# A change to a kernel

A Trainium2 kernel in Tile. Each change is traced through the code before it is run; then its result is given, and at the end why.

## The inputs

From the reference program:

~~~python
D_MODEL = 1024
BATCH = 1
SEQ = 512
DEPTH = 1
D_MIX = D_MODEL
ATT_WIDTH = D_MIX // 2
SSM_WIDTH = D_MIX - ATT_WIDTH
ATT_HEAD_DIM = 64
ATT_V_DIM = 2 * ATT_HEAD_DIM
ATT_HEADS = ATT_WIDTH // ATT_V_DIM
Q_BLOCK = 128
SSM_GROUP = 16
SSM_GROUPS = SSM_WIDTH // SSM_GROUP
SSM_STATE = 64
DT_MIN = 1e-3
DT_MAX = 1e-1
D_FF = 2816
D_IN = 3 * ATT_WIDTH + SSM_WIDTH
EPS = 1e-6
kernel_name = "hybrid_diffattn_s5_macaron_layer"
~~~

The reference program's inputs, by name, type and shape:

~~~text
x: float32 [1, 512, 1024]
ff1_pre_g: float32 [1, 1024]
ff1_w_gate: float32 [1, 1024, 2816]
ff1_w_up: float32 [1, 1024, 2816]
ff1_w_down: float32 [1, 2816, 1024]
ff1_post_g: float32 [1, 1024]
mix_pre_g: float32 [1, 1024]
w_in: float32 [1, 1024, 2048]
lambda_q1: float32 [1, 64]
lambda_k1: float32 [1, 64]
lambda_q2: float32 [1, 64]
lambda_k2: float32 [1, 64]
attn_subln_g: float32 [1, 128]
ssm_a_re: float32 [1, 32, 64]
ssm_a_im: float32 [1, 32, 64]
ssm_log_dt: float32 [1, 32]
ssm_b_re: float32 [1, 32, 64, 16]
ssm_b_im: float32 [1, 32, 64, 16]
ssm_c_re: float32 [1, 32, 16, 64]
ssm_c_im: float32 [1, 32, 16, 64]
ssm_d: float32 [1, 512]
ssm_w_glu: float32 [1, 512, 512]
ssm_b_glu: float32 [1, 512]
ssm_norm_g: float32 [1, 512]
w_out: float32 [1, 1024, 1024]
mix_post_g: float32 [1, 1024]
ff2_pre_g: float32 [1, 1024]
ff2_w_gate: float32 [1, 1024, 2816]
ff2_w_up: float32 [1, 1024, 2816]
ff2_w_down: float32 [1, 2816, 1024]
ff2_post_g: float32 [1, 1024]
~~~

## The kernel

This version passes the check below.

~~~python
from contextlib import ExitStack
import concourse.bass as bass
import concourse.tile as tile
from concourse import mybir
from concourse.masks import make_causal_mask, make_identity
from concourse._compat import with_exitstack
F32 = mybir.dt.float32
F32R = mybir.dt.float32r
BF16 = mybir.dt.bfloat16
I32 = mybir.dt.int32
AF = mybir.ActivationFunctionType
ALU = mybir.AluOpType
AX = mybir.AxisListType
P = 128
SEQ, DM, FF = 512, 1024, 2816
NT = SEQ // P
KD = DM // P
NF = FF // P
HEADS, HD, VD = 4, 64, 128
GROUPS, STATE, CH = 32, 64, 16
SW = GROUPS * CH
GP = GROUPS // 2
TC = 8
NC = SEQ // TC
EPS = 1e-6
LAM_INIT = 0.2
MASK = -1e30
DELAY = 3000
PSLOTS = 8
@with_exitstack
def hybrid_layer(
    ctx: ExitStack,
    tc: tile.TileContext,
    x, ff1_pre_g, ff1_w_gate, ff1_w_up, ff1_w_down, ff1_post_g,
    mix_pre_g, w_in, lambda_q1, lambda_k1, lambda_q2, lambda_k2, attn_subln_g,
    ssm_a_re, ssm_a_im, ssm_log_dt, ssm_b_re, ssm_b_im, ssm_c_re, ssm_c_im,
    ssm_d, ssm_w_glu, ssm_b_glu, ssm_norm_g, w_out, mix_post_g,
    ff2_pre_g, ff2_w_gate, ff2_w_up, ff2_w_down, ff2_post_g,
    out,
):
    nc = tc.nc
    act, dve, pool, pe, sp = nc.scalar, nc.vector, nc.gpsimd, nc.tensor, nc.sync
    const = ctx.enter_context(tc.tile_pool(name="const", bufs=1))
    ring = ctx.enter_context(tc.tile_pool(name="ring", bufs=4))
    heap = ctx.enter_context(tc.tile_pool(name="heap", bufs=15))
    gains = ctx.enter_context(tc.tile_pool(name="gains", bufs=2))
    tmp = ctx.enter_context(tc.tile_pool(name="tmp", bufs=6))
    small = ctx.enter_context(tc.tile_pool(name="small", bufs=1))
    psum = ctx.enter_context(tc.tile_pool(name="psum", bufs=4, space=bass.MemoryType.PSUM))
    dram = ctx.enter_context(tc.tile_pool(name="dram", bufs=1, space=bass.MemoryType.DRAM))
    def page(shape, dtype=F32, name="page"):
        return heap.tile(shape, dtype, tag="page", name=name)
    def scratch(shape, dtype=F32, name="scratch"):
        return tmp.tile(shape, dtype, tag="scratch", name=name)
    def tiny(n, name="tiny", bufs=None, dtype=F32):
        return small.tile([P, n], dtype, tag=f"{name}{n}", name=name, bufs=bufs)
    def bank(tag="m", name="bank"):
        return psum.tile([P, 512], F32, tag=tag, name=name)
    ident = const.tile([P, P], F32, name="ident")
    make_identity(nc, ident)
    identb = const.tile([P, P], BF16, name="identb")
    pool.tensor_copy(identb, ident)
    cmask = const.tile([P, P], BF16, name="cmask")
    make_causal_mask(nc, cmask, MASK)
    mhalf = const.tile([P, 1], F32, name="mhalf")
    pool.memset(mhalf, -0.5)
    x_sb = [const.tile([P, DM], F32, name=f"x{t}") for t in range(NT)]
    for t in range(NT):
        act.dma_start(out=x_sb[t], in_=x[0, t * P:(t + 1) * P, :])
    def gain_row(g, n, name):
        tl = gains.tile([P, n], F32, tag="gain", name=name)
        pool.dma_start(out=tl, in_=g[0:1, 0:n].broadcast_to([P, n]))
        return tl
    def split(raw, wh, wl):
        act.copy(wh, raw)
        dve.tensor_tensor(wl, raw, wh.bitcast(F32), ALU.subtract)
    def weights(src, shape):
        raw = ring.tile(shape, F32, tag="raw", name="raw", bufs=3)
        sp.dma_start(out=raw, in_=src)
        wh = ring.tile(shape, F32R, tag="wh", name="wh")
        wl = ring.tile(shape, F32R, tag="wl", name="wl")
        split(raw, wh, wl)
        return wh, wl
    def mm3(ps, a, b, start, stop):
        pe.matmul(ps, a[0], b[0], start=start, stop=False)
        pe.matmul(ps, a[0], b[1], start=False, stop=False)
        pe.matmul(ps, a[1], b[0], start=False, stop=stop)
    def rsqrt_of(parts, eps):
        r = tiny(1, "rinv", bufs=8)
        if len(parts) == 2:
            s = tiny(1, "ssum", bufs=8)
            pool.tensor_tensor(s, parts[0], parts[1], ALU.add)
        else:
            s = parts[0]
        pool.tensor_scalar(r, s, eps, None, ALU.add)
        pool.tensor_tensor(r, r, mhalf, ALU.pow)
        return r
    def sum_sq(src, scale):
        junk = scratch(list(src.shape), BF16, "junk")
        s = tiny(1, "ss", bufs=12)
        act.activation(junk, src, AF.Square, scale=scale, accum_out=s)
        return s
    class Normed:
        def __init__(self, gain):
            self.g = gain_row(gain, DM, "pre_g")
            self.hi = [page([P, 4, SEQ], F32R, "xn_hi") for _ in range(2)]
            self.lo = [page([P, 4, SEQ], F32R, "xn_lo") for _ in range(2)]
        def tile(self, t):
            xt = x_sb[t]
            ss = [sum_sq(xt[:, h * 512:(h + 1) * 512], 1.0 / 32) for h in range(2)]
            r = rsqrt_of(ss, EPS)
            for h in range(2):
                xs = scratch([P, 512], F32, "xs")
                cs = slice(h * 512, (h + 1) * 512)
                dve.scalar_tensor_tensor(xs, xt[:, cs], r, self.g[:, cs], ALU.mult, ALU.mult)
                ps = bank(name="ps_xn")
                for k in range(4):
                    pe.transpose(ps[:, k * P:(k + 1) * P], xs[:, k * P:(k + 1) * P], ident)
                pv = ps.rearrange("p (k t) -> p k t", k=4)
                hi = self.hi[h][:, :, t * P:(t + 1) * P]
                act.copy(hi, pv)
                dve.tensor_tensor(self.lo[h][:, :, t * P:(t + 1) * P], pv, hi.bitcast(F32), ALU.subtract)
        def get(self, k, a=0, b=SEQ):
            return self.hi[k // 4][:, k % 4, a:b], self.lo[k // 4][:, k % 4, a:b]
    def col_weights(w, c0):
        return weights(w[0, :, c0:c0 + P].rearrange("(k p) c -> p k c", p=P), [P, KD, P])
    def col_mm(ps, w, xn, a, b):
        for k in range(KD):
            mm3(ps[:, a:b], (w[0][:, k, :], w[1][:, k, :]), xn.get(k, a, b), k == 0, k == KD - 1)
    def row_products(lhs, w, nf, c0, last, done, hooks={}):
        acc = [bank("acc", "acc") for _ in range(NT)]
        units = {}
        def rhs(f):
            if f // 2 not in units:
                src = w[0, (f // 2) * 256:(f // 2) * 256 + 256, c0:c0 + 512]
                units[f // 2] = weights(src.rearrange("(f p) c -> p f c", p=P), [P, 2, 512])
            u = units[f // 2]
            return u[0][:, f % 2, :], u[1][:, f % 2, :]
        def step(f, t):
            hi, lo = lhs(f)
            ts = slice(t * P, (t + 1) * P)
            mm3(acc[t], (hi[:, ts], lo[:, ts]), rhs(f), f == 0, f == nf - 1)
        for f in range(nf - last):
            for t in range(NT):
                step(f, t)
            if f in hooks:
                hooks[f]()
        for t in range(NT):
            for f in range(nf - last, nf):
                step(f, t)
            done(t, acc[t])
    def out_block(lhs, w, nf, last, gain, half, finished, hooks={}):
        g = gain_row(gain, DM, "post_g")
        keep = page([P, NT, 512], F32, "half0")
        ss0 = {}
        sc, eps = (1.0 / 16, 4 * EPS) if half else (1.0 / 32, EPS)
        def done0(t, ps):
            ss0[t] = sum_sq(ps, sc)
            dve.tensor_tensor(keep[:, t, :], ps, g[:, 0:512], ALU.mult)
        def done1(t, ps):
            ss1 = sum_sq(ps, sc)
            r = rsqrt_of([ss0[t], ss1], eps)
            h1 = scratch([P, 512], F32, "h1")
            dve.tensor_tensor(h1, ps, g[:, 512:1024], ALU.mult)
            dve.scalar_tensor_tensor(x_sb[t][:, 0:512], keep[:, t, :], r, x_sb[t][:, 0:512], ALU.mult, ALU.add)
            dve.scalar_tensor_tensor(x_sb[t][:, 512:1024], h1, r, x_sb[t][:, 512:1024], ALU.mult, ALU.add)
            finished(t)
        row_products(lhs, w, nf, 0, last, done0)
        row_products(lhs, w, nf, 512, last, done1, hooks)
    def gate_up(xn, w_gate, w_up, hooks={}):
        h = {}
        def finish(f, ps_g, ps_u):
            if f % 2 == 0:
                h[f // 2] = page([P, 2, 2, SEQ], F32R, "h")
            sg = scratch([P, SEQ], F32, "sg")
            act.activation(sg, ps_g, AF.Silu)
            hf = scratch([P, SEQ], F32, "hf")
            dve.tensor_tensor(hf, sg, ps_u, ALU.mult)
            hi, lo = h[f // 2][:, f % 2, 0, :], h[f // 2][:, f % 2, 1, :]
            act.copy(hi, hf)
            dve.tensor_tensor(lo, hf, hi.bitcast(F32), ALU.subtract)
        lead = 2
        first = []
        for f in range(lead):
            for w in (w_gate, w_up):
                first.append((bank("acc", "ps_gu"), col_weights(w, f * P)))
        for a, b in ((0, 256), (256, 512)):
            for ps, wu in first:
                col_mm(ps, wu, xn, a, b)
        for f in range(lead):
            finish(f, first[2 * f][0], first[2 * f + 1][0])
        for f in range(lead, NF):
            pair = []
            for w in (w_gate, w_up):
                ps = bank("acc", "ps_gu")
                col_mm(ps, col_weights(w, f * P), xn, 0, SEQ)
                pair.append(ps)
            finish(f, *pair)
            if f in hooks:
                hooks[f]()
        return lambda f: (h[f // 2][:, f % 2, 0, :], h[f // 2][:, f % 2, 1, :])
    def horner(z, coefs, n, name):
        acc = tiny(n, name)
        dve.tensor_scalar(acc, z, coefs[0], coefs[1], ALU.mult, ALU.add)
        for c in coefs[2:]:
            dve.tensor_tensor(acc, acc, z, ALU.mult)
            dve.tensor_scalar(acc, acc, c, None, ALU.add)
        return acc
    MAGIC = 12582912.0
    def round_to_int(z, scale, n):
        k = tiny(n, "rk")
        dve.tensor_scalar(k, z, scale, None, ALU.mult)
        dve.tensor_scalar(k, k, MAGIC, None, ALU.add)
        dve.tensor_scalar(k, k, MAGIC, None, ALU.subtract)
        return k
    def reduced(z, k, parts, n):
        r = tiny(n, "rr")
        src = z
        for c in parts:
            dve.scalar_tensor_tensor(r, k, -c, src, ALU.mult, ALU.add)
            src = r
        return r
    def exp_rows(o, z, n):
        y = tiny(n, "ey")
        dve.tensor_scalar(y, z, 175.0, -174.0, ALU.min, ALU.max)
        dve.tensor_scalar(y, y, 0.5, None, ALU.mult)
        k = round_to_int(y, 1.4426950408889634, n)
        r = reduced(y, k, (0.693359375, -2.12194440e-4), n)
        p = horner(r, (1.9875691500e-4, 1.3981999507e-3, 8.3334519073e-3, 4.1665795894e-2,
                       1.6666665459e-1, 5.0000001201e-1), n, "ep")
        dve.tensor_tensor(p, p, r, ALU.mult)
        dve.tensor_tensor(p, p, r, ALU.mult)
        dve.tensor_tensor(p, p, r, ALU.add)
        dve.tensor_scalar(p, p, 1.0, None, ALU.add)
        ki = tiny(n, "eki", dtype=I32)
        dve.tensor_scalar(k, k, 127.0, None, ALU.add)
        dve.tensor_copy(ki, k)
        dve.tensor_single_scalar(ki, ki, 23, ALU.logical_shift_left)
        dve.tensor_tensor(p, p, ki.bitcast(F32), ALU.mult)
        dve.tensor_tensor(o, p, p, ALU.mult)
    def sincos_rows(s_out, c_out, z, n):
        k = round_to_int(z, 0.6366197723675814, n)
        r = reduced(z, k, (1.5703125, 4.837512969970703125e-4, 7.5497899548918821e-8), n)
        z2 = tiny(n, "z2")
        dve.tensor_tensor(z2, r, r, ALU.mult)
        s = horner(z2, (-1.9515295891e-4, 8.3321608736e-3, -1.6666654611e-1), n, "sp")
        dve.tensor_tensor(s, s, z2, ALU.mult)
        dve.tensor_tensor(s, s, r, ALU.mult)
        dve.tensor_tensor(s, s, r, ALU.add)
        c = horner(z2, (2.443315711809948e-5, -1.388731625493765e-3, 4.166664568298827e-2), n, "cp")
        dve.tensor_tensor(c, c, z2, ALU.mult)
        dve.tensor_scalar(c, c, -0.5, None, ALU.add)
        dve.tensor_tensor(c, c, z2, ALU.mult)
        dve.tensor_scalar(c, c, 1.0, None, ALU.add)
        ki = tiny(n, "ski", bufs=2, dtype=I32)
        dve.tensor_copy(ki, k)
        kn = tiny(n, "ski", bufs=2, dtype=I32)
        dve.tensor_single_scalar(kn, ki, 1, ALU.add)
        def bits(src, b, scale, add):
            m = tiny(n, "skm", bufs=1, dtype=I32)
            dve.tensor_single_scalar(m, src, b, ALU.bitwise_and)
            f = tiny(n, "skf", bufs=4)
            dve.tensor_copy(f, m)
            dve.tensor_scalar(f, f, scale, add, ALU.mult, ALU.add)
            return f
        odd = bits(ki, 1, 1.0, 0.0)
        even = bits(ki, 1, -1.0, 1.0)
        ssign = bits(ki, 2, -1.0, 1.0)
        csign = bits(kn, 2, -1.0, 1.0)
        for dst, a, b, sg in ((s_out, s, c, ssign), (c_out, c, s, csign)):
            t1 = tiny(n, "st", bufs=2)
            t2 = tiny(n, "st", bufs=2)
            dve.tensor_tensor(t1, a, even, ALU.mult)
            dve.tensor_tensor(t2, b, odd, ALU.mult)
            dve.tensor_tensor(t1, t1, t2, ALU.add)
            dve.tensor_tensor(dst, t1, sg, ALU.mult)
    def cmul_rows(o, a, b):
        t = tiny(2 * GP, "cm_t").rearrange("p (r g) -> p r g", r=2)
        u = tiny(2 * GP, "cm_u").rearrange("p (r g) -> p r g", r=2)
        dve.tensor_tensor(t, a, b[:, 0:1, :].broadcast_to([P, 2, GP]), ALU.mult)
        dve.tensor_tensor(u, a, b[:, 1:2, :].broadcast_to([P, 2, GP]), ALU.mult)
        dve.tensor_tensor(o[:, 0, :], t[:, 0, :], u[:, 1, :], ALU.subtract)
        dve.tensor_tensor(o[:, 1, :], t[:, 1, :], u[:, 0, :], ALU.add)
    def cmul_wide(o_re, o_im, a_re, a_im, f, g0, ng, inner):
        fr = f[:, 0, g0:g0 + ng].unsqueeze(2).broadcast_to([P, ng, inner])
        fi = f[:, 1, g0:g0 + ng].unsqueeze(2).broadcast_to([P, ng, inner])
        t = [pslot([P, ng, inner], F32, "cw") for _ in range(2)]
        dve.tensor_tensor(t[0], a_re, fr, ALU.mult)
        pool.tensor_tensor(t[1], a_im, fi, ALU.mult)
        dve.tensor_tensor(o_re, t[0], t[1], ALU.subtract)
        t = [pslot([P, ng, inner], F32, "cw") for _ in range(2)]
        dve.tensor_tensor(t[0], a_re, fi, ALU.mult)
        pool.tensor_tensor(t[1], a_im, fr, ALU.mult)
        dve.tensor_tensor(o_im, t[0], t[1], ALU.add)
    class Ssm:
        pass
    S = Ssm()
    slots = []
    def pslot(shape, dtype=F32, name=""):
        if not slots:
            for _ in range(PSLOTS // 4):
                pg = page([P, 4, 512], F32, "pslots")
                slots.extend(pg[:, j, :] for j in range(4))
        sl = slots[len(slots) and pslot.n % len(slots)]
        pslot.n += 1
        n = 1
        for d in shape[1:]:
            n *= d
        sl = sl[0:shape[0], 0:n]
        if len(shape) == 3:
            sl = sl.rearrange("p (a b) -> p a b", a=shape[1])
        if len(shape) == 4:
            sl = sl.rearrange("p (a b c) -> p a b c", a=shape[1], b=shape[2])
        return sl
    pslot.n = 0
    def ssm_small():
        rows = pslot([GP, 3, P], F32, "ssm_rows")
        sp.dma_start(out=rows[:, 0, :], in_=ssm_a_re[0].rearrange("(g two) p -> g (two p)", two=2))
        sp.dma_start(out=rows[:, 1, :], in_=ssm_a_im[0].rearrange("(g two) p -> g (two p)", two=2))
        ldt = const.tile([GP, 2], F32, name="ldt")
        sp.dma_start(out=ldt, in_=ssm_log_dt[0].rearrange("(g two) -> g two", two=2))
        dve.tensor_copy(rows[:, 2, :].rearrange("g (two p) -> g two p", two=2),
                        ldt.unsqueeze(2).broadcast_to([GP, 2, STATE]))
        lamv = pslot([P, 4, HD], F32, "lamv")
        for i, v in enumerate((lambda_q1, lambda_k1, lambda_q2, lambda_k2)):
            pool.dma_start(out=lamv[:, i, :], in_=v[0:1, :].broadcast_to([P, HD]))
        ps = bank(name="ps_par")
        for i in range(3):
            pe.transpose(ps[:, i * GP:(i + 1) * GP], rows[:, i, :], ident[0:GP, 0:GP])
        lam = const.tile([P, 2, GP], F32, name="lam")
        dve.tensor_copy(lam, ps[:, 0:2 * GP].rearrange("p (r g) -> p r g", r=2))
        args = const.tile([P, GP + 2], F32, name="exp_args")
        dve.tensor_copy(args[:, 0:GP], ps[:, 2 * GP:3 * GP])
        lp = pslot([P, 2, HD], F32, "lamp")
        dve.tensor_tensor(lp, lamv[:, 0:4:2, :], lamv[:, 1:4:2, :], ALU.mult)
        dve.tensor_reduce(args[:, GP:GP + 2], lp, AX.X, ALU.add)
        ex = const.tile([P, GP + 2], F32, name="exp_vals")
        exp_rows(ex, args, GP + 2)
        dt = ex[:, 0:GP]
        S.coef = const.tile([P, 2], F32, name="coef")
        pool.memset(S.coef[:, 0:1], 1.0)
        dve.tensor_tensor(S.coef[:, 1:2], ex[:, GP + 1:GP + 2], ex[:, GP:GP + 1], ALU.subtract)
        dve.tensor_scalar(S.coef[:, 1:2], S.coef[:, 1:2], -LAM_INIT, None, ALU.add)
        zr, zi = tiny(GP, "zr"), tiny(GP, "zi")
        dve.tensor_tensor(zr, lam[:, 0, :], dt, ALU.mult)
        dve.tensor_tensor(zi, lam[:, 1, :], dt, ALU.mult)
        mag = const.tile([P, GP], F32, name="mag")
        exp_rows(mag, zr, GP)
        ph = [const.tile([P, 2, GP], F32, name=f"phase{i}") for i in range(10)]
        sincos_rows(ph[0][:, 1, :], ph[0][:, 0, :], zi, GP)
        a = [const.tile([P, 2, GP], F32, name=f"a{i}") for i in range(3)]
        dve.tensor_tensor(a[0], ph[0], mag.unsqueeze(1).broadcast_to([P, 2, GP]), ALU.mult)
        for i in range(2):
            cmul_rows(a[i + 1], a[i], a[i])
        for i in range(9):
            cmul_rows(ph[i + 1], ph[i], ph[i])
        r8 = const.tile([P, GP], F32, name="r8")
        dve.tensor_tensor(r8, mag, mag, ALU.mult)
        dve.tensor_tensor(r8, r8, r8, ALU.mult)
        dve.tensor_tensor(r8, r8, r8, ALU.mult)
        den = tiny(GP, "den")
        d2 = tiny(GP, "d2")
        dve.tensor_tensor(den, lam[:, 0, :], lam[:, 0, :], ALU.mult)
        dve.tensor_tensor(d2, lam[:, 1, :], lam[:, 1, :], ALU.mult)
        dve.tensor_tensor(den, den, d2, ALU.add)
        dve.reciprocal(den, den)
        num = const.tile([P, 2, GP], F32, name="num")
        dve.tensor_copy(num, a[0])
        dve.tensor_scalar(num[:, 0, :], num[:, 0, :], -1.0, None, ALU.add)
        cl = const.tile([P, 2, GP], F32, name="conj_lam")
        dve.tensor_tensor(cl, lam, den.unsqueeze(1).broadcast_to([P, 2, GP]), ALU.mult)
        dve.tensor_scalar(cl[:, 1, :], cl[:, 1, :], -1.0, None, ALU.mult)
        fac = const.tile([P, 2, GP], F32, name="bfac")
        cmul_rows(fac, num, cl)
        S.a, S.ph, S.r8, S.fac = a, ph, r8, fac
        drow = pslot([GROUPS, CH], F32, "drow")
        sp.dma_start(out=drow, in_=ssm_d[0].rearrange("(g h) -> g h", h=CH))
        psd = bank(name="ps_d")
        pe.transpose(psd[0:CH, 0:GROUPS], drow, ident[0:GROUPS, 0:GROUPS])
        dcol = const.tile([CH, GROUPS], F32, name="dcol")
        dve.tensor_copy(dcol, psd[0:CH, 0:GROUPS])
        S.dcol = dcol
    def ssm_tables():
        cs = page([P, 2, GP, NC], F32, "phases")
        pool.memset(cs[:, 0, :, 0:1], 1.0)
        pool.memset(cs[:, 1, :, 0:1], 0.0)
        n = 1
        i = 3
        while n < NC:
            for g0 in range(0, GP, 8):
                gs = slice(g0, g0 + 8)
                cmul_wide(cs[:, 0, gs, n:2 * n], cs[:, 1, gs, n:2 * n],
                          cs[:, 0, gs, 0:n], cs[:, 1, gs, 0:n], S.ph[i], g0, 8, n)
            n *= 2
            i += 1
        S.cs_d = dram.tile([P, 2 * GP * NC], F32, name="cs_d")
        S.im_d = dram.tile([P, 4, 1024], F32, name="im_d")
        S.om_d = dram.tile([P, 4, 1024], F32, name="om_d")
        sp.dma_start(out=S.cs_d, in_=cs.rearrange("p r g c -> p (r g c)"))
        bt = pslot([P, 2, GP, CH], F32, "bt")
        sp.dma_start(out=bt[:, 0], in_=ssm_b_re[0].rearrange("(g two) p h -> (two p) g h", two=2))
        sp.dma_start(out=bt[:, 1], in_=ssm_b_im[0].rearrange("(g two) p h -> (two p) g h", two=2))
        prep = page([P, 4, 512], F32, "prep")
        bb = prep[:, 0, :].rearrange("p (r g h) -> p r g h", r=2, g=GP)
        c0 = prep[:, 1, :].rearrange("p (r g h) -> p r g h", r=2, g=GP)
        b2 = prep[:, 2, :].rearrange("p (g h) -> p g h", h=CH)
        c2 = prep[:, 3, :].rearrange("p (g h) -> p g h", h=CH)
        cmul_wide(bb[:, 0], bb[:, 1], bt[:, 0], bt[:, 1], S.fac, 0, GP, CH)
        for ri, c in enumerate((ssm_c_re, ssm_c_im)):
            ct = pslot([P, 4, 2, STATE], F32, "ct")
            for dup in range(2):
                sp.dma_start(out=ct[:, :, dup, :], in_=c[0].rearrange("(q g) h p -> (g h) q p", q=4))
            psc = bank(name="ps_c")
            for q in range(4):
                pe.transpose(psc[:, q * P:(q + 1) * P], ct[:, q].rearrange("p d s -> p (d s)"), ident)
            pv = psc.rearrange("p (g two h) -> p two g h", two=2, h=CH)
            for two in range(2):
                rows = slice(two * 64, two * 64 + 64)
                dve.tensor_copy(c0[rows, ri], pv[rows, two])
        for two in range(2):
            rows = slice(two * 64, two * 64 + 64)
            dve.tensor_copy(b2[0:64, two::2, :], bb[rows, 0])
            dve.tensor_copy(b2[64:128, two::2, :], bb[rows, 1])
            dve.tensor_copy(c2[0:64, two::2, :], c0[rows, 0])
            dve.tensor_scalar(c2[64:128, two::2, :], c0[rows, 1], -1.0, None, ALU.mult)
        S.prep = (bb, b2, c0, c2)
        S.kd = kd = dram.tile([CH, GROUPS, 112 + P], F32, name="kd")
        zt = pslot([CH, 112], F32, "zt")
        pool.memset(zt, 0.0)
        for q in range(4):
            sp.dma_start(out=kd[:, q * 8:q * 8 + 8, 0:112], in_=zt.unsqueeze(1).broadcast_to([CH, 8, 112]))
    def ssm_maps(blk):
        if True:
            bb, b2, c0, c2 = S.prep
            kd = S.kd
            g0 = blk * 4
            itca = page([P, 2, 2, 4, TC, CH], F32, "itca")
            it = itca[:, 0]
            dve.tensor_copy(it[:, :, :, 7, :], bb[:, :, g0:g0 + 4, :])
            m, i = 1, 0
            while m < TC:
                iv = it.rearrange("p r g t h -> p r g (t h)")
                src = slice((TC - m) * CH, TC * CH)
                dst = slice((TC - 2 * m) * CH, (TC - m) * CH)
                cmul_wide(iv[:, 0, :, dst], iv[:, 1, :, dst], iv[:, 0, :, src], iv[:, 1, :, src],
                          S.a[i], g0, 4, m * CH)
                m *= 2
                i += 1
            imom = page([P, 2, 1024], F32, "imom")
            imv = imom[:, 0, :].rearrange("p (r g s) -> p r g s", r=2, g=4)
            for ri in range(2):
                ps = bank(name="ps_it")
                for g in range(4):
                    pe.transpose(ps[:, g * P:(g + 1) * P], it[:, ri, g].rearrange("p t h -> p (t h)"), ident)
                act.copy(imv[:, ri], ps.rearrange("p (g s) -> p g s", g=4))
            ca = itca[:, 1]
            cv = ca.rearrange("p r g t h -> p r g (t h)")
            cmul_wide(ca[:, 0, :, 0, :], ca[:, 1, :, 0, :], c0[:, 0, g0:g0 + 4, :], c0[:, 1, g0:g0 + 4, :],
                      S.a[0], g0, 4, CH)
            m, i = 1, 0
            while m < TC:
                src = slice(0, m * CH)
                dst = slice(m * CH, 2 * m * CH)
                cmul_wide(cv[:, 0, :, dst], cv[:, 1, :, dst], cv[:, 0, :, src], cv[:, 1, :, src],
                          S.a[i], g0, 4, m * CH)
                m *= 2
                i += 1
            om = imom[:, 1, :].rearrange("p (g s) -> p g s", g=8)
            for two in range(2):
                rows = slice(two * 64, two * 64 + 64)
                dve.tensor_copy(om[0:64, two::2, :], cv[rows, 0])
                dve.tensor_scalar(om[64:128, two::2, :], cv[rows, 1], -1.0, None, ALU.mult)
            for q in range(2):
                ksb = pslot([CH, 4, P], F32, "ksb")
                gs = slice(blk * 8 + q * 4, blk * 8 + q * 4 + 4)
                ps = bank(name="ps_k")
                for g in range(4):
                    gg = blk * 8 + q * 4 + g
                    pe.matmul(ps[0:CH, g * P:g * P + CH], b2[:, gg, :], c2[:, gg, :],
                              start=(g == 0), stop=False, skip_group_check=True)
                    pe.matmul(ps[0:CH, g * P + CH:(g + 1) * P], b2[:, gg, :], om[:, q * 4 + g, 0:112],
                              start=False, stop=(g == 3), skip_group_check=True)
                act.copy(ksb, ps[0:CH].rearrange("p (g s) -> p g s", g=4))
                dd = pslot([CH, 4, CH], F32, "dd")
                pool.tensor_tensor(dd, S.dcol[:, gs].unsqueeze(2).broadcast_to([CH, 4, CH]),
                                   ident[0:CH, 0:CH].unsqueeze(1).broadcast_to([CH, 4, CH]), ALU.mult)
                pool.tensor_tensor(ksb[:, :, 0:CH], ksb[:, :, 0:CH], dd, ALU.add)
                sp.dma_start(out=kd[:, gs, 112:112 + P], in_=ksb)
            sp.dma_start(out=S.im_d[:, blk, :], in_=imom[:, 0, :])
            sp.dma_start(out=S.om_d[:, blk, :], in_=imom[:, 1, :])
    def ssm_load_states():
        S.cs = page([P, 2, GP, NC], F32, "phases")
        sp.dma_start(out=S.cs.rearrange("p r g c -> p (r g c)"), in_=S.cs_d)
        S.im = []
        for j in range(2):
            t = page([P, 2, 1024], F32, "im")
            sp.dma_start(out=t, in_=S.im_d[:, 2 * j:2 * j + 2, :])
            S.im += [t[:, 0], t[:, 1]]
    def ssm_load_outputs():
        S.mm, S.om = [], []
        for j in range(2):
            t = page([P, 2, 1024], F32, "om")
            sp.dma_start(out=t, in_=S.om_d[:, 2 * j:2 * j + 2, :])
            S.om += [t[:, 0], t[:, 1]]
            t = page([P, 2, 1024], F32, "mm")
            tv = t.rearrange("p b (g s) -> p (b g) s", s=P)
            for tau in range(TC):
                sp.dma_start(out=tv[tau * CH:(tau + 1) * CH],
                             in_=S.kd[:, j * 16:j * 16 + 16, 112 - 16 * tau:240 - 16 * tau])
            S.mm += [t[:, 0], t[:, 1]]
    ud = dram.tile([SW, SEQ], F32, name="ud")
    def ssm_project(xn):
        units = [(bank("acc", "ps_u"), col_weights(w_in, 1536 + j * P)) for j in range(4)]
        for a, b in ((0, 256), (256, 512)):
            for ps, wu in units:
                col_mm(ps, wu, xn, a, b)
        for j, (ps, _) in enumerate(units):
            ut = scratch([P, TC, NC], F32, "ut")
            act.copy(ut, ps.rearrange("p (c t) -> p t c", t=TC))
            act.dma_start(out=ud[j * P:(j + 1) * P, :], in_=ut.rearrange("p t c -> p (t c)"))
        S.u = page([P, GROUPS, NC], F32, "u")
        for hf in range(2):
            src = ud[hf * 256:(hf + 1) * 256, :].rearrange("(g h) (t c) -> t h g c", h=CH, t=TC)
            for tau in range(TC):
                sp.dma_start(out=S.u[tau * CH:(tau + 1) * CH, hf * 16:hf * 16 + 16, :], in_=src[tau])
        S.g = page([P, 4, SW], F32, "g")
        S.x = {}
    def ssm_states(blk):
        imv = S.im[blk].rearrange("p (r g s) -> p r g s", r=2, g=4)
        ps = bank(name="ps_s")
        pv = ps.rearrange("p (r gc) -> p r gc", r=2)
        for g in range(4):
            for two in range(2):
                for ri in range(2):
                    pe.matmul(pv[two * 64:two * 64 + 64, ri, g * NC:(g + 1) * NC],
                              imv[:, ri, g, two * 64:two * 64 + 64], S.u[:, blk * 8 + g * 2 + two, :],
                              start=True, stop=True, skip_group_check=True)
        gs = slice(blk * 4, blk * 4 + 4)
        cos = S.cs[:, 0, gs, :].rearrange("p g c -> p (g c)").unsqueeze(1).broadcast_to([P, 2, 256])
        sin = S.cs[:, 1, gs, :].rearrange("p g c -> p (g c)").unsqueeze(1).broadcast_to([P, 2, 256])
        tcos = scratch([P, 2, 256], F32, "tcos")
        tsin = scratch([P, 2, 256], F32, "tsin")
        dve.tensor_tensor(tcos, pv, cos, ALU.mult)
        dve.tensor_tensor(tsin, pv, sin, ALU.mult)
        z = scratch([P, 2, 256], F32, "z")
        pool.tensor_tensor(z[:, 0], tcos[:, 0], tsin[:, 1], ALU.add)
        pool.tensor_tensor(z[:, 1], tcos[:, 1], tsin[:, 0], ALU.subtract)
        w = scratch([P, 2, 256], F32, "w")
        for ri in range(2):
            for g in range(4):
                cs = slice(g * NC, (g + 1) * NC)
                dve.tensor_tensor_scan(w[:, ri, cs], S.r8[:, blk * 4 + g:blk * 4 + g + 1].broadcast_to([P, NC]),
                                       z[:, ri, cs], 0.0, ALU.mult, ALU.add)
        wcos = scratch([P, 2, 256], F32, "wcos")
        wsin = scratch([P, 2, 256], F32, "wsin")
        dve.tensor_tensor(wcos, w, cos, ALU.mult)
        pool.tensor_tensor(wsin, w, sin, ALU.mult)
        xt = scratch([P, 8, NC], F32, "xt")
        pool.memset(xt[:, :, 0:1], 0.0)
        v = lambda tl, ri, rows: tl[rows, ri, :].rearrange("p (g c) -> p g c", g=4)[:, :, 0:NC - 1]
        for two in range(2):
            rows = slice(two * 64, two * 64 + 64)
            dve.tensor_tensor(xt[0:64, two::2, 1:NC], v(wcos, 0, rows), v(wsin, 1, rows), ALU.subtract)
            dve.tensor_tensor(xt[64:128, two::2, 1:NC], v(wcos, 1, rows), v(wsin, 0, rows), ALU.add)
        S.x[blk] = xt
    def ssm_outputs(blk):
        mm = S.mm[blk].rearrange("p (g i par h) -> p g par i h", g=8, i=4, par=2)
        om = S.om[blk].rearrange("p (g i par h) -> p g par i h", g=8, i=4, par=2)
        ps = bank(name="ps_y")
        for par in range(2):
            for g in range(8):
                o = ps[par * 64:par * 64 + 64, g * 64:(g + 1) * 64]
                pe.matmul(o, S.u[:, blk * 8 + g, :], mm[:, g, par], start=(g == 0), stop=False, skip_group_check=True)
                pe.matmul(o, S.x[blk][:, g, :], om[:, g, par], start=False, stop=(g == 7), skip_group_check=True)
        act.activation(S.g[:, :, blk * P:(blk + 1) * P].rearrange("p i (g h) -> p i g h", h=CH),
                       ps.rearrange("p (g i h) -> p i g h", g=8, i=4), AF.Gelu_apprx_tanh)
    def glu_init():
        S.wg = [weights(ssm_w_glu[0, j * 256:(j + 1) * 256, :].rearrange("(k p) c -> p k c", p=P), [P, 2, SW])
                for j in range(2)]
        S.bias = gain_row(ssm_b_glu, SW, "b_glu")
        S.ng = gain_row(ssm_norm_g, SW, "norm_g")
        S.o = [page([P, 4, SEQ], F32R, "o_ssm") for _ in range(2)]
    def glu(i):
        gi = S.g[:, i, :]
        ps = bank(name="ps_gt")
        for k in range(4):
            pe.transpose(ps[:, k * P:(k + 1) * P], gi[:, k * P:(k + 1) * P], ident)
        gh = scratch([P, 512], F32R, "gh")
        gl = scratch([P, 512], F32R, "gl")
        split(ps, gh, gl)
        pz = bank(name="ps_z")
        for k in range(4):
            ks = slice(k * P, (k + 1) * P)
            mm3(pz, (gh[:, ks], gl[:, ks]), (S.wg[k // 2][0][:, k % 2, :], S.wg[k // 2][1][:, k % 2, :]),
                k == 0, k == 3)
        zt = scratch([P, 512], F32, "zt2")
        dve.tensor_tensor(zt, pz, S.bias, ALU.add)
        th = scratch([P, 512], F32, "th")
        act.activation(th, zt, AF.Tanh, scale=0.5)
        og = scratch([P, 512], F32, "og")
        dve.scalar_tensor_tensor(og, th, 1.0, gi, ALU.add, ALU.mult)
        ss = sum_sq(og, 0.5 / (512.0 ** 0.5))
        r = rsqrt_of([ss], EPS)
        rh = tiny(1, "rh", bufs=4)
        pool.tensor_scalar(rh, r, 0.5, None, ALU.mult)
        dve.scalar_tensor_tensor(og, og, rh, S.ng, ALU.mult, ALU.mult)
        po = bank(name="ps_os")
        for k in range(4):
            pe.transpose(po[:, k * P:(k + 1) * P], og[:, k * P:(k + 1) * P], ident)
        pv = po.rearrange("p (k par c) -> p k par c", k=4, par=2)
        for par in range(2):
            hi = S.o[0][:, :, 2 * i + par::TC]
            act.copy(hi, pv[:, :, par, :])
            dve.tensor_tensor(S.o[1][:, :, 2 * i + par::TC], pv[:, :, par, :], hi.bitcast(F32), ALU.subtract)
    A = Ssm()
    def att_values(xn):
        A.v = page([P, NT, HEADS * VD], F32, "v")
        row_products(xn.get, w_in, KD, 1024, 2, lambda t, ps: act.copy(A.v[:, t, :], ps))
        A.sub = const.tile([P, VD], F32, name="subln")
        pool.dma_start(out=A.sub, in_=attn_subln_g[0:1, :].broadcast_to([P, VD]))
        dve.tensor_scalar(A.sub, A.sub, 1.0 - LAM_INIT, None, ALU.mult)
        A.o = []
    def att_project(h, xn):
        qk = page([P, 3, SEQ], F32, "qk")
        ps = bank("acc", "ps_q")
        col_mm(ps, col_weights(w_in, h * P), xn, 0, SEQ)
        pool.memset(qk[64:128, 0, :], 0.0)
        pool.memset(qk[0:64, 1, :], 0.0)
        act.mul(qk[0:64, 0, :], ps[0:64], HD ** -0.5)
        act.mul(qk[64:128, 1, :], ps[64:128], HD ** -0.5)
        ps = bank("acc", "ps_k2")
        col_mm(ps, col_weights(w_in, 512 + h * P), xn, 0, SEQ)
        act.copy(qk[:, 2, :], ps)
        return qk
    def attend(h, qk):
        if h % 2 == 0:
            A.o.append(page([P, 2, 2, SEQ], F32R, "o_att"))
        po = bank("acc", "ps_o")
        for i in range(NT):
            n = (i + 1) * P
            pr, ssum = [], tiny(2, "psum", bufs=4)
            for c in range(2):
                ps = bank(name="ps_sc")
                pe.matmul(ps[:, 0:n], qk[:, c, i * P:(i + 1) * P], qk[:, 2, 0:n], start=True, stop=False)
                pe.matmul(ps[:, i * P:n], identb, cmask, start=False, stop=True)
                mx = tiny(1, "mx", bufs=8)
                dve.tensor_reduce(mx, ps[:, 0:n], AX.X, ALU.max, negate=True)
                p = scratch([P, SEQ], F32, "p")
                act.activation(p[:, 0:n], ps[:, 0:n], AF.Exp, bias=mx, accum_out=ssum[:, c:c + 1])
                pr.append(p)
            rc = tiny(2, "rc", bufs=4)
            dve.reciprocal(rc, ssum)
            dve.tensor_tensor(rc, rc, S.coef, ALU.mult)
            dve.tensor_scalar(pr[0][:, 0:n], pr[0][:, 0:n], rc[:, 0:1], None, ALU.mult)
            dve.scalar_tensor_tensor(pr[0][:, 0:n], pr[1][:, 0:n], rc[:, 1:2], pr[0][:, 0:n], ALU.mult, ALU.add)
            pt = bank(name="ps_at")
            for kb in range(i + 1):
                pe.transpose(pt[:, kb * P:(kb + 1) * P], pr[0][:, kb * P:(kb + 1) * P], ident)
            at = scratch([P, SEQ], F32, "at")
            act.copy(at[:, 0:n], pt[:, 0:n])
            os = slice(i * VD, (i + 1) * VD)
            for kb in range(i + 1):
                pe.matmul(po[:, os], at[:, kb * P:(kb + 1) * P], A.v[:, kb, h * VD:(h + 1) * VD],
                          start=(kb == 0), stop=(kb == i), skip_group_check=True)
            ss = sum_sq(po[:, os], 1.0 / (VD ** 0.5))
            r = rsqrt_of([ss], EPS)
            on = scratch([P, VD], F32, "on")
            dve.scalar_tensor_tensor(on, po[:, os], r, A.sub, ALU.mult, ALU.mult)
            pq = bank(name="ps_ot")
            pe.transpose(pq[:, 0:P], on, ident)
            hi = A.o[h // 2][:, h % 2, 0, i * P:(i + 1) * P]
            act.copy(hi, pq[:, 0:P])
            dve.tensor_tensor(A.o[h // 2][:, h % 2, 1, i * P:(i + 1) * P], pq[:, 0:P], hi.bitcast(F32), ALU.subtract)
    xn = Normed(ff1_pre_g)
    for t in range(NT):
        xn.tile(t)
    def later(fn, *args):
        def run():
            here = tc.cur_priority
            tc.cur_priority = here + DELAY
            fn(*args)
            tc.cur_priority = here
        return run
    lhs = gate_up(xn, ff1_w_gate, ff1_w_up,
                  {2: later(ssm_small), 3: later(ssm_tables), 4: later(ssm_maps, 0), 6: later(ssm_maps, 1),
                   8: later(ssm_maps, 2), 10: later(ssm_maps, 3)})
    def next_norm(gain):
        box = {}
        def fin(t):
            if "n" not in box:
                box["n"] = Normed(gain)
            box["n"].tile(t)
        return box, fin
    box, fin = next_norm(mix_pre_g)
    out_block(lhs, ff1_w_down, NF, 6, ff1_post_g, True, fin, {1: ssm_load_states, 13: ssm_load_outputs})
    xn = box["n"]
    ssm_project(xn)
    for b in range(4):
        ssm_states(b)
    att_values(xn)
    for b in range(4):
        ssm_outputs(b)
    qk = {0: att_project(0, xn)}
    glu_init()
    for i in range(4):
        glu(i)
    qk[1] = att_project(1, xn)
    attend(0, qk[0])
    qk[2] = att_project(2, xn)
    attend(1, qk[1])
    qk[3] = att_project(3, xn)
    attend(2, qk[2])
    attend(3, qk[3])
    def mixed(f):
        if f < 4:
            return S.o[0][:, f, :], S.o[1][:, f, :]
        f -= 4
        return A.o[f // 2][:, f % 2, 0, :], A.o[f // 2][:, f % 2, 1, :]
    class WOut:
        def __getitem__(self, idx):
            b, rows, cols = idx
            r0 = (rows.start + 512) % 1024
            return w_out[b, r0:r0 + 256, cols]
    box, fin = next_norm(ff2_pre_g)
    out_block(mixed, WOut(), 8, 4, mix_post_g, False, fin)
    xn = box["n"]
    lhs = gate_up(xn, ff2_w_gate, ff2_w_up)
    def store(t):
        act.dma_start(out=out[0, t * P:(t + 1) * P, :], in_=x_sb[t])
    out_block(lhs, ff2_w_down, NF, 6, ff2_post_g, True, store)
_INS = [
    "x", "ff1_pre_g", "ff1_w_gate", "ff1_w_up", "ff1_w_down", "ff1_post_g",
    "mix_pre_g", "w_in", "lambda_q1", "lambda_k1", "lambda_q2", "lambda_k2", "attn_subln_g",
    "ssm_a_re", "ssm_a_im", "ssm_log_dt", "ssm_b_re", "ssm_b_im", "ssm_c_re", "ssm_c_im",
    "ssm_d", "ssm_w_glu", "ssm_b_glu", "ssm_norm_g", "w_out", "mix_post_g",
    "ff2_pre_g", "ff2_w_gate", "ff2_w_up", "ff2_w_down", "ff2_post_g",
]
_OUTS = [((1, 512, 1024), "float32")]
def kernel(**inputs):
    import numpy as _np
    import concourse.bacc as _bacc
    import concourse.tile as _tile
    from concourse import mybir as _mybir
    from concourse.bass_utils import run_bass_kernel_spmd as _run
    nc = _bacc.Bacc("TRN2", target_bir_lowering=False, num_devices=1)
    arrays, args = {}, []
    for name in _INS:
        a = _np.ascontiguousarray(inputs[name])
        arrays[f"in_{name}_dram"] = a
        args.append(nc.dram_tensor(f"in_{name}_dram", a.shape, _mybir.dt.from_np(a.dtype), kind="ExternalInput").ap())
    for i, (shape, dtype) in enumerate(_OUTS):
        dt = _mybir.dt.from_np(_np.dtype(dtype))
        args.append(nc.dram_tensor(f"out_{i}_dram", shape, dt, kind="ExternalOutput").ap())
    with _tile.TileContext(nc) as tc:
        hybrid_layer(tc, *args)
    r = _run(nc, [arrays], core_ids=[0])
    got = tuple(r.results[0][f"out_{i}_dram"] for i in range(len(_OUTS)))
    return got[0]
~~~

## The check

Each version is built for the chip and then run in the instruction-level simulator with its race detector on. The run must end, and the outputs must be finite and agree with the reference within bounds. A version can fail by a data race, a semaphore race, a deadlock, NaN or inf, wrong values, a read of memory that it has not written, or a refusal by the build. The simulator fills memory that was never written with NaN and refuses most reads of bytes that still belong to an earlier tile. Tile gives a tile its slot at its first write; tiles of one tag take their slots in the order in which the code first writes them, while other ready work may be reordered; a deadlock over slots is found when the kernel is built. The race detector takes semaphore waits and drains, with what follows from them, as order. Queue order serves between TensorE's matmuls and transposes, except in the row-tile case below; on another engine it does not order a compute instruction's write after an earlier compute instruction's read, whatever the distance. It also counts as data races, when nothing orders them, two engines on one PSUM bank and 32-partition quadrant, reads included; two matmuls from different row tiles of one tiling mode into one bank and quadrant; and two Pool instructions in which different Q7 cores both read or both write the same 16 partitions, the cores being counted from each operand's start partition. A wait on an engine's compute instruction covers its earlier compute instructions. Most reads of SBUF or PSUM bytes last written under another tensor's name are refused, padding included.

## Change 1, to the kernel above

~~~diff
--- before.py
+++ after.py
@@ -25,7 +25,7 @@
 EPS = 1e-6
 LAM_INIT = 0.2
 MASK = -1e30
-DELAY = 3000
+STEPS = 2
 PSLOTS = 8
 @with_exitstack
 def hybrid_layer(
@@ -167,7 +167,7 @@
             finished(t)
         row_products(lhs, w, nf, 0, last, done0)
         row_products(lhs, w, nf, 512, last, done1, hooks)
-    def gate_up(xn, w_gate, w_up, hooks={}):
+    def gate_up(xn, w_gate, w_up, tick=None):
         h = {}
         def finish(f, ps_g, ps_u):
             if f % 2 == 0:
@@ -195,9 +195,9 @@
                 ps = bank("acc", "ps_gu")
                 col_mm(ps, col_weights(w, f * P), xn, 0, SEQ)
                 pair.append(ps)
+                if tick:
+                    tick()
             finish(f, *pair)
-            if f in hooks:
-                hooks[f]()
         return lambda f: (h[f // 2][:, f % 2, 0, :], h[f // 2][:, f % 2, 1, :])
     def horner(z, coefs, n, name):
         acc = tiny(n, name)
@@ -327,6 +327,7 @@
         ps = bank(name="ps_par")
         for i in range(3):
             pe.transpose(ps[:, i * GP:(i + 1) * GP], rows[:, i, :], ident[0:GP, 0:GP])
+        yield
         lam = const.tile([P, 2, GP], F32, name="lam")
         dve.tensor_copy(lam, ps[:, 0:2 * GP].rearrange("p (r g) -> p r g", r=2))
         args = const.tile([P, GP + 2], F32, name="exp_args")
@@ -335,7 +336,9 @@
         dve.tensor_tensor(lp, lamv[:, 0:4:2, :], lamv[:, 1:4:2, :], ALU.mult)
         dve.tensor_reduce(args[:, GP:GP + 2], lp, AX.X, ALU.add)
         ex = const.tile([P, GP + 2], F32, name="exp_vals")
+        yield
         exp_rows(ex, args, GP + 2)
+        yield
         dt = ex[:, 0:GP]
         S.coef = const.tile([P, 2], F32, name="coef")
         pool.memset(S.coef[:, 0:1], 1.0)
@@ -346,14 +349,17 @@
         dve.tensor_tensor(zi, lam[:, 1, :], dt, ALU.mult)
         mag = const.tile([P, GP], F32, name="mag")
         exp_rows(mag, zr, GP)
+        yield
         ph = [const.tile([P, 2, GP], F32, name=f"phase{i}") for i in range(10)]
         sincos_rows(ph[0][:, 1, :], ph[0][:, 0, :], zi, GP)
+        yield
         a = [const.tile([P, 2, GP], F32, name=f"a{i}") for i in range(3)]
         dve.tensor_tensor(a[0], ph[0], mag.unsqueeze(1).broadcast_to([P, 2, GP]), ALU.mult)
         for i in range(2):
             cmul_rows(a[i + 1], a[i], a[i])
         for i in range(9):
             cmul_rows(ph[i + 1], ph[i], ph[i])
+        yield
         r8 = const.tile([P, GP], F32, name="r8")
         dve.tensor_tensor(r8, mag, mag, ALU.mult)
         dve.tensor_tensor(r8, r8, r8, ALU.mult)
@@ -372,6 +378,7 @@
         dve.tensor_scalar(cl[:, 1, :], cl[:, 1, :], -1.0, None, ALU.mult)
         fac = const.tile([P, 2, GP], F32, name="bfac")
         cmul_rows(fac, num, cl)
+        yield
         S.a, S.ph, S.r8, S.fac = a, ph, r8, fac
         drow = pslot([GROUPS, CH], F32, "drow")
         sp.dma_start(out=drow, in_=ssm_d[0].rearrange("(g h) -> g h", h=CH))
@@ -391,6 +398,7 @@
                 gs = slice(g0, g0 + 8)
                 cmul_wide(cs[:, 0, gs, n:2 * n], cs[:, 1, gs, n:2 * n],
                           cs[:, 0, gs, 0:n], cs[:, 1, gs, 0:n], S.ph[i], g0, 8, n)
+                yield
             n *= 2
             i += 1
         S.cs_d = dram.tile([P, 2 * GP * NC], F32, name="cs_d")
@@ -406,6 +414,7 @@
         b2 = prep[:, 2, :].rearrange("p (g h) -> p g h", h=CH)
         c2 = prep[:, 3, :].rearrange("p (g h) -> p g h", h=CH)
         cmul_wide(bb[:, 0], bb[:, 1], bt[:, 0], bt[:, 1], S.fac, 0, GP, CH)
+        yield
         for ri, c in enumerate((ssm_c_re, ssm_c_im)):
             ct = pslot([P, 4, 2, STATE], F32, "ct")
             for dup in range(2):
@@ -417,6 +426,7 @@
             for two in range(2):
                 rows = slice(two * 64, two * 64 + 64)
                 dve.tensor_copy(c0[rows, ri], pv[rows, two])
+            yield
         for two in range(2):
             rows = slice(two * 64, two * 64 + 64)
             dve.tensor_copy(b2[0:64, two::2, :], bb[rows, 0])
@@ -444,6 +454,7 @@
                 dst = slice((TC - 2 * m) * CH, (TC - m) * CH)
                 cmul_wide(iv[:, 0, :, dst], iv[:, 1, :, dst], iv[:, 0, :, src], iv[:, 1, :, src],
                           S.a[i], g0, 4, m * CH)
+                yield
                 m *= 2
                 i += 1
             imom = page([P, 2, 1024], F32, "imom")
@@ -453,16 +464,19 @@
                 for g in range(4):
                     pe.transpose(ps[:, g * P:(g + 1) * P], it[:, ri, g].rearrange("p t h -> p (t h)"), ident)
                 act.copy(imv[:, ri], ps.rearrange("p (g s) -> p g s", g=4))
+                yield
             ca = itca[:, 1]
             cv = ca.rearrange("p r g t h -> p r g (t h)")
             cmul_wide(ca[:, 0, :, 0, :], ca[:, 1, :, 0, :], c0[:, 0, g0:g0 + 4, :], c0[:, 1, g0:g0 + 4, :],
                       S.a[0], g0, 4, CH)
+            yield
             m, i = 1, 0
             while m < TC:
                 src = slice(0, m * CH)
                 dst = slice(m * CH, 2 * m * CH)
                 cmul_wide(cv[:, 0, :, dst], cv[:, 1, :, dst], cv[:, 0, :, src], cv[:, 1, :, src],
                           S.a[i], g0, 4, m * CH)
+                yield
                 m *= 2
                 i += 1
             om = imom[:, 1, :].rearrange("p (g s) -> p g s", g=8)
@@ -470,6 +484,7 @@
                 rows = slice(two * 64, two * 64 + 64)
                 dve.tensor_copy(om[0:64, two::2, :], cv[rows, 0])
                 dve.tensor_scalar(om[64:128, two::2, :], cv[rows, 1], -1.0, None, ALU.mult)
+            yield
             for q in range(2):
                 ksb = pslot([CH, 4, P], F32, "ksb")
                 gs = slice(blk * 8 + q * 4, blk * 8 + q * 4 + 4)
@@ -486,8 +501,14 @@
                                    ident[0:CH, 0:CH].unsqueeze(1).broadcast_to([CH, 4, CH]), ALU.mult)
                 pool.tensor_tensor(ksb[:, :, 0:CH], ksb[:, :, 0:CH], dd, ALU.add)
                 sp.dma_start(out=kd[:, gs, 112:112 + P], in_=ksb)
+                yield
             sp.dma_start(out=S.im_d[:, blk, :], in_=imom[:, 0, :])
             sp.dma_start(out=S.om_d[:, blk, :], in_=imom[:, 1, :])
+    def ssm_parameters():
+        yield from ssm_small()
+        yield from ssm_tables()
+        for blk in range(4):
+            yield from ssm_maps(blk)
     def ssm_load_states():
         S.cs = page([P, 2, GP, NC], F32, "phases")
         sp.dma_start(out=S.cs.rearrange("p r g c -> p (r g c)"), in_=S.cs_d)
@@ -674,16 +695,13 @@
     xn = Normed(ff1_pre_g)
     for t in range(NT):
         xn.tile(t)
-    def later(fn, *args):
-        def run():
-            here = tc.cur_priority
-            tc.cur_priority = here + DELAY
-            fn(*args)
-            tc.cur_priority = here
-        return run
-    lhs = gate_up(xn, ff1_w_gate, ff1_w_up,
-                  {2: later(ssm_small), 3: later(ssm_tables), 4: later(ssm_maps, 0), 6: later(ssm_maps, 1),
-                   8: later(ssm_maps, 2), 10: later(ssm_maps, 3)})
+    background = ssm_parameters()
+    def tick():
+        for _ in range(STEPS):
+            next(background, None)
+    lhs = gate_up(xn, ff1_w_gate, ff1_w_up, tick)
+    for _ in background:
+        pass
     def next_norm(gain):
         box = {}
         def fin(t):
~~~

### Trace

1. The diff, hunk by hunk.
 - `DELAY` goes and `STEPS = 2` comes. `later`, which raised `tc.cur_priority`, goes too.
 - `gate_up` takes `tick`, called once after each `col_mm` for f from 2, so twice per f and before `finish(f, *pair)`. The hooks used to run after `finish`.
 - `ssm_small`, `ssm_tables` and `ssm_maps` become generators. Their instructions and `pslot` order stay the same; only the places where they mix with `gate_up` change.
 - `ssm_parameters` chains them, and after `gate_up` the loop `for _ in background` drains the rest.
 - Touched: the order of tag "page" (15 slots) between h, pslots, phases, prep, itca and imom. Tag "m" banks and the `tiny` tags keep their own order.

2. Generator mechanics. Does a name get read before it is set? `S.a, S.ph, S.r8, S.fac` are set after the seventh yield of `ssm_small`, and `yield from ssm_small()` ends before `ssm_tables` starts. `S.prep` and `S.kd` are set before `ssm_maps`. `ps`, `rows` and the other locals survive a yield. `next(background, None)` is harmless once exhausted. `im_d`, `om_d` and `kd` are all written before `ssm_load_states` is reached, because the drain loop precedes `out_block`. This closes.

3. Counting the segments.
 - `ssm_small` has 7 yields.
 - `ssm_tables`: n = 1, 2, 4, 8, 16, 32 with two g0 each gives 12, then 1 after `bb`, then 2 for `ct`. The running total is 22.
 - `ssm_maps`, per block: 3 (`it`), 2 (imom copies), 1 (`ca`), 3, 1 (`om`), 2 (`q`), which is 12. Four blocks bring the total to 70.
 - The ticks make 4 `next` calls per f, so f covers segments 4(f-2)+1 to 4(f-2)+4. Over f = 2..21 that is 80 calls. Segment 71 ends the generator in f = 19.

4. Positions of page allocations. Block b starts at segment 23+12b with `itca`. Its imom page is first written by `act.copy(imv[:, ri], ...)` in segment 26+12b.
 - Block 0: itca at segment 23 (f=7), imom at 26 (f=8).
 - Block 1: itca at 35 (f=10), imom at 38 (f=11).
 - Block 2: itca at 47 (f=13), imom at 50 (f=14).
 - Block 3: itca at 59 (f=16), imom at 62 (f=17).
 - h pages: h[k] is first written in `finish(2k)`, after the ticks of f = 2k.

5. Question: do the 15 page slots still suffice? Long-lived pages during `gate_up`:
 - `xn` hi and lo, 4 pages, read by every `col_mm` up to f = 21;
 - the two `pslots` pages, used round-robin until the `dd` of block 3, so each is held until then;
 - `prep`, read by block 3 (`b2`, `c2`, `c0`).
 That is 7. Every h page lives until `row_products` of `ff1_w_down`, after `gate_up`. So 8 slots remain for h, itca and imom, plus phases early on.

6. The former order for comparison: block 3 ran after `finish(10)`, with h0..h5. 7 + 6 + itca + imom = 15, an exact fit. So the old code had no spare page.

7. Early trips of the new order.
 - prep in segment 20 (f=6): xn 4, pslots 2, phases 1, h0..h2 3, prep 1: 11.
 - Block 0's imom (f=8): 7 + h0..h3 + 2 = 13, or 14 if phases is still waiting for its DMA.
 - Block 1's itca (f=10): h0..h4, 7 + 5 + 1 = 13 once block 0's pages go. Its imom (f=11): 7 + 6 + 2 = 15. It fits.
 - h6 is first written in `finish(12)`. It needs block 1's itca to be released. The last reads of that page are the `om` copies in segment 44, the last of f = 12's ticks, which need no further page. h6 gets that slot.
 - Block 2's itca (segment 47, f=13) needs block 1's imom. Its last readers, the DMAs to `S.im_d` and `S.om_d`, are issued in segment 47 before that itca. It fits: 7 + h0..h6 7 + 1 = 15.

8. Block 2's imom (segment 50, f=14, before `finish(14)`): 7 + 7 + itca2 + imom2 = 16 against 15. What could free a slot?
 - itca2: its real half feeds the transposes whose results go to imom2, and its `ca` half is read by `dve.tensor_copy(om[0:64, two::2, :], cv[rows, 0])`, which writes imom2. Its last accessors wait on imom2.
 - pslots and prep: needed by block 2's `q` loop, which reads `om` in imom2, and by block 3, which lies after it.
 - h0..h6: needed by the down projection, which also needs the later h pages.
 - xn: needed through f = 21. This one needs a closer look.

9. Can the matmuls run on to f = 21 while h7 waits behind imom2 in tag order? `finish` frees its banks without h: `act.activation(sg, ps_g, AF.Silu)` and `dve.tensor_tensor(hf, sg, ps_u, ALU.mult)` write scratch only. So "acc" banks do return for a while. However each `hf` stays held, since `act.copy(hi, hf)` waits for an h page that cannot be given.
 - Scratch has 6 slots. hf14, hf15, hf16, hf17 and hf18 hold five. sg19 takes the sixth. hf19 finds none, and sg19 is released only by the multiplication that writes hf19.
 - Hence ps_u of f=19 keeps its bank. f=20's pair takes two, f=21's gate takes the fourth, and f=21's up product has no bank. Its `col_mm` reads k = 0..7 and so all four xn pages.
 - xn is therefore never released. Had scratch been larger this escape could have opened; with `bufs=6` it does not.

10. Does any freedom in scheduling avoid it? h7, itca3 and the following pages come after imom2 in the tag's write order, so none can pass it, and passing would only take more slots. The pages held are fixed by data dependences, by the tag's write order and by the slots of scratch and "acc" (step 9), not by priorities. Even with imom2 granted somehow, block 3's itca at f=16 would meet 7 + h0..h7 = 15 already.

11. Remaining places, briefly. "m" banks: each `bank(name=...)` user evacuates its bank without needing an acc bank, and `ps_par` held across a yield is read in the next segment. PSUM banks and waits are handled per tile, and no operand changed its engine or memory. The `tiny` tags of the ssm code and the norms are used only in sequence, and the order within the ssm code is unchanged. Nothing here fails ahead of step 8.

12. Weighing. The spread over f = 2..19 lets the h pages grow to seven while block 2 still needs itca and imom beside xn, pslots and prep: 16 pages for 15 slots, with every release behind the blocked page. It follows on every schedule, and such a cycle is found when the kernel is built. The forecast is a deadlock over the "page" slots, met at block 2's imom.

Verdict before the run: it deadlocks (chance of passing: 4 in 100).

### Result

The version deadlocked.

~~~text
DeadlockException: Deadlock detected!
Tile b_glu_4217 (needed by I-4218, InstDMACopy from kernel.py::72) is waiting for a slot of tag 'gain' of pool 'gains' (bufs=2); all of that tag's slots are held by post_g_2562, pre_g_3235.
Tile imom_1887 (needed by I-2024, InstTensorCopy from kernel.py::485) is waiting for a slot of tag 'page' of pool 'heap' (bufs=15); all of that tag's slots are held by h_1140, h_1348, h_1549, h_1733, h_443, h_609, h_948, itca_1830, prep_1133, pslots_487, pslots_488, xn_hi_103, xn_hi_104, xn_lo_105, xn_lo_106.
Tile hf_2421 (needed by I-2422, InstTensorTensor from kernel.py::178) is waiting for a slot of tag 'scratch' of pool 'tmp' (bufs=6); all of that tag's slots are held by hf_1940, hf_2030, hf_2141, hf_2234, hf_2325, sg_2419.
Tile ps_gu_2525 (needed by I-2532, InstMatmult from kernel.py::85) is waiting for a slot of tag 'acc' of pool 'psum' (bufs=4); all of that tag's slots are held by ps_gu_2386, ps_gu_2425, ps_gu_2456, ps_gu_2494.
Tile wh_2661 (needed by I-2663, InstTensorCopy from kernel.py::75) is waiting for a slot of tag 'wh' (without tag= or offset=, a tile's tag is its name) of pool 'ring' (bufs=4); all of that tag's slots are held by wh_2528, wh_2571, wh_2601, wh_2631.
Tile raw_2749 (needed by I-2750, InstDMACopy from kernel.py::79) is waiting for a slot of tag 'raw' (without tag= or offset=, a tile's tag is its name) of pool 'ring' (bufs=3); all of that tag's slots are held by raw_2659, raw_2689, raw_2719.
If the tiles on a line above must be live at the same time, raise bufs= for their tag or give some of them another tag.
  line 772, in kernel: with _tile.TileContext(nc) as tc:
~~~

## Trying a fix

Step 8 found it: `imom_1887` is block 2's page, and its 15 holders are four xn, two pslots, `prep_1133`, `itca_1830` and seven h pages. `STEPS = 2` lets h6 precede it; the repair tried here is to finish the maps while fewer h pages exist.

~~~diff
--- before.py
+++ after.py
@@ -26,5 +26,5 @@
 LAM_INIT = 0.2
 MASK = -1e30
-STEPS = 2
+STEPS = 4
 PSLOTS = 8
 @with_exitstack
~~~

Each f now makes 8 `next` calls. Block 2's imom (segment 50) falls in f=8 with h0..h3: 13 pages. Block 3's imom (segment 62) falls in f=9 with h0..h4: 14. Segment 71 ends in f=10; h5 makes at most 15. Later xn plus h0..h10 is again 15, once pslots, prep and the last maps pages are released by work already issued. The other waits follow from the page cycle. The remaining risk is a hidden fault in the normal-priority interleaving. Chance of passing: 91 in 100.

The patched version passed the check.

The run confirms that at four `next` calls per tick the page slots suffice; the patched version was not run on a chip. The patch cures the fault: the maps finish while fewer h pages are open, with no wait added. It gives up part of the spread, since the generator now ends in f = 10 instead of f = 19. The run does not show each page count separately.

## Why change 1 failed

The rule that decides the case is that each live tile of a tag needs its own slot, and that the tag's first writes keep code order. The notes and `bufs=15` give it. Before the change, the hook at 10 placed block 3 after only six h pages had been opened, and no h page was opened until its instructions had all been written.

On a chip. The build stops while the instructions are being ordered, so no program exists and nothing reaches a chip.

The trace in hindsight. The forecast was right. Step 8 decided it, with steps 4 and 5 supplying positions and holders, and the stalled chain of step 9 is confirmed by the message. Two details are false, and neither changes the forecast. Step 8 calls the half that feeds the transposes real, but `it = itca[:, 0]` holds both the real and the imaginary parts. Step 5 holds both `pslots` pages until the `dd` of block 3, but by the round-robin count the `ksb` and `dd` of each block fall in the first page. The second page is last used by block 3's last `cmul_wide`, still after the blocked `imom`. The `gain` line, about `b_glu_4217`, is a later wait that the trace did not list; the patched version leaves those lines unchanged and passes.

To carry over. When setup work is spread over a loop that opens tiles of the same tag, number the segments, find the iteration of each first write, and count live tiles there against bufs; check also whether the loop can run on far enough to free any of them.
